# A change to a kernel

A Trainium2 kernel in raw Bass. Each change is traced through the code before it is run; then its result is given, and at the end why.

## The inputs

From the reference program:

~~~python
D_MODEL = 1024
BATCH = 1
SEQ = 512
DEPTH = 2
N_MIXERS = 3
BLOCK = 128
NORM_EPS = 1e-6
SB_HEADS = 16
SB_HEAD_DIM = 64
SB_WIDTH = SB_HEADS * SB_HEAD_DIM
MLA_HEADS = 8
MLA_NOPE_DIM = 128
MLA_ROPE_DIM = 64
MLA_QK_DIM = MLA_NOPE_DIM + MLA_ROPE_DIM
MLA_V_DIM = 128
MLA_Q_RANK = 256
MLA_KV_RANK = 128
MLA_WIDTH = MLA_HEADS * MLA_V_DIM
ROPE_THETA = 10000.0
SWA_HEADS = 16
SWA_KV_HEADS = 4
SWA_GROUP = SWA_HEADS // SWA_KV_HEADS
SWA_HEAD_DIM = 64
SWA_WINDOW = 128
SWA_WIDTH = SWA_HEADS * SWA_HEAD_DIM
HEAD_DIM = 64
D_FF = 4 * D_MODEL
Q_BLOCK = 128
A_HEADS = D_MODEL // (2 * HEAD_DIM)
IDX_HEADS = 4
DSA_TOPK = 256
B_HEADS = D_MODEL // (2 * HEAD_DIM)
B_KV_GROUPS = 2
CMP_BLOCK = 32
CMP_STRIDE = 16
CMP_HIDDEN = 256
SLC_BLOCK = 64
SLC_TOPN = 16
WINDOW = 512
C_HEADS = D_MODEL // (2 * HEAD_DIM)
EVEN_SPLITS = (A_HEADS * HEAD_DIM, HEAD_DIM, HEAD_DIM, IDX_HEADS * HEAD_DIM, HEAD_DIM, IDX_HEADS, B_HEADS * HEAD_DIM, 6 * B_KV_GROUPS * HEAD_DIM, 3 * B_HEADS)
def setup_inputs(seed=0):
    out = dict(first_inputs(seed))
    for name, value in second_inputs(seed + 1).items():
        if name != "x":
            out[name + "_2"] = value
    return out
def setup_inputs(seed=0):
    import zlib
    import numpy as np
    out = dict(_drawn_inputs(seed))
    spreads = {}
    factors = {'l0_norm': 3.201,
     'l1_norm': 8.0,
     'l1_q_a_norm': 8.0,
     'l1_kv_a_norm': 8.0,
     'l1_q_head_norm': 8.0,
     'l1_k_head_norm': 8.0,
     'even_cmp_pe_2': 64.0,
     'odd_lambda_2': 40.992,
     'odd_subln_g_2': 23.736,
     'mix_norm_g_2': 8.0,
     'mlp_norm_g_2': 64.0,
     'even_w_in_2': 8.0,
     'even_cmp_w1_2': 8.0,
     'even_cmp_w2_2': 8.0,
     'even_w_out_2': 8.0}
    for name, (base, spread) in spreads.items():
        noise = np.random.default_rng([zlib.crc32(name.encode()), seed]).standard_normal(out[name].shape)
        drawn = base * np.exp(spread * noise) if base else spread * noise
        out[name] = jnp.asarray(drawn.astype(out[name].dtype))
    for name, factor in factors.items():
        out[name] = (out[name] * factor).astype(out[name].dtype)
    return out
~~~

## The kernel

This version passes the check below. Parts that the changes do not touch are left out, as marked.

~~~python
import math
from contextlib import ExitStack
import numpy as np
import concourse.bass as bass
from concourse import mybir
F32 = mybir.dt.float32
FR = mybir.dt.float32r
BF16 = mybir.dt.bfloat16
ALU = mybir.AluOpType
ACT = mybir.ActivationFunctionType
AX = mybir.AxisListType
T = 512
NT = 4
DM = 1024
KT = 8
# ... lines 16 to 18 left out
BW = 1024
PACE = 3
NR, NS = 2, 3
# ... lines 22 to 40 left out
    def inc(self, sem, *keys):
        self.n[sem] = self.n.get(sem, 0) + 1
        for key in keys:
            assert self.table.get(key, (sem, self.n[sem])) == (sem, self.n[sem]), (key, sem)
            self.table[key] = (sem, self.n[sem])
        return self.sems.get(sem), 1
    def at(self, *key):
        if not self.sems:
            return None, 0
        sem, n = self.table[key]
        return self.sems[sem], n
    def dma(self, sem, n=1):
        self.n.setdefault(sem, 0)
        return self.sems.get(sem), 16 * n
# ... lines 55 to 57 left out
    def wait_ge(self, sem, n):
        if sem is None or self.seen.get(id(sem), 0) >= n:
            return
        self.seen[id(sem)] = n
        self.e.wait_ge(sem, n)
# ... lines 63 to 68 left out
class Turns:
# ... lines 70 to 73 left out
    def take(self, name, free):
        j = self.i % len(self.bufs)
        self.i += 1
        was, self.free[j] = self.free[j], free
        self.of[name] = j
        return self.bufs[j], was
    def __getitem__(self, name):
        return self.bufs[self.of.get(name, 0)]
class Banks:
# ... lines 83 to 86 left out
    def take(self, name, *free, of=range(8)):
        j = of[self.i % len(of)]
        self.i += 1
        return self.hold(name, j, *free)
    def hold(self, name, j, *free):
        was, self.free[j] = self.free[j], free
        self.of[name] = j
        return self.aps[j], was
# ... lines 95 to 97 left out
    def __init__(self, name, n, i, scale, rows, copy_on, pairs, bias, ok, v, first=True, before=None,
                 close=None, gate=None, after=None, fill=None):
        self.name, self.n, self.i, self.scale, self.rows, self.copy_on = name, n, i, scale, rows, copy_on
        self.pairs, self.bias, self.ok, self.v, self.first = pairs, bias, ok, v, first
        self.before, self.close, self.gate, self.after, self.fill = before, close, gate, after, fill
def program(nc, A, out):
    ctx = ExitStack()
    with ctx:
        def sb(name, shape, dt=F32):
            return ctx.enter_context(nc.sbuf_tensor(name, shape, dt))
        def alias(specs):
            with ExitStack() as c:
                return [c.enter_context(nc.sbuf_tensor(n, s, d)) for n, s, d in specs]
        X = sb("X", [128, KT, T])
        HH = sb("HH", [128, KT, T], FR)
        HL = sb("HL", [128, KT, T], FR)
        WRAW = [sb(f"WRAW{i}", [128, BW]) for i in range(NR)]
        WH = [sb(f"WH{i}", [128, BW], FR) for i in range(NS)]
        WL = [sb(f"WL{i}", [128, BW], FR) for i in range(NS)]
# ... lines 117 to 120 left out
        CF = sb("CF", [128, 640])
        CM = sb("CM", [128, 128])
        CB = sb("CB", [128, 128 * 3 + 1024], BF16)
        ROPE = sb("ROPE", [128, 2, T])
        GC = sb("GC", [128, GAIN_W])
        RS = sb("RS", [128, T])
        TMP = sb("TMP", [128, 4, T])
        EPSC = sb("EPSC", [128, 5])
        ACC = sb("ACC", [128, T])
        EHH, EHL = sb("EHH", [128, 2, 62], FR), sb("EHL", [128, 2, 62], FR)
# ... lines 131 to 140 stand in the diff
            ("mkn", [128, 8, T], F32), ("mkr", [128, 4, T], F32), ("mv", [128, NT, DM], F32)])
        mkpe, mksq = MORE[:, 0:T], MORE[:, T:2 * T]
        (eqa, eka, eqi, eki, eqb, eks, ekw, ekc, evc, enat, ebh, ebl, evh, evl, ekcT, evbd, esel, esc) = alias([
            ("eqa", [128, 4, T], F32), ("eka", [128, 2, T], FR), ("eqi", [128, 2, T], F32), ("eki", [128, T], F32),
# ... lines 145 to 149 left out
        EQ = alias([("under", [128, 25 * T + NT * 348], F32), ("EQ", [128, 7, T], FR)])[1]
        esum = MORE[0:62, 512:1024].rearrange("p (w n) -> p w n", w=2)
        EPC = MORE[:, 0:512].rearrange("p (i n) -> p i n", i=2)
        oraw, _, ov, OS, OX = alias([("oraw", [128, KT, T], F32), ("under_oraw", [128, KT, T], F32),
                                     ("ov", [128, NT, DM], F32), ("OS", [128, 12, T], FR), ("OX", [128, T], F32)])
        HIDH0, HIDL0, HIDH1, HIDL1 = alias([(f"HID{i}", [128, KT, T], FR) for i in range(4)])
        HID = [(HIDH0, HIDL0), (HIDH1, HIDL1)]
        og0 = alias([(n, [128, KT, T], FR) for n in ("OG0H", "OG0L")])
        og1 = alias([("under_h", [128, KT, T], F32), ("OG1H", [128, KT, T], FR), ("under_l", [128, 4, T], F32),
                     ("OG1L", [128, KT, T], FR)])[1::2]
        (EALL,) = alias([("EALL", [128, 25, T], FR)])
        og3 = alias([(n, [128, KT, T], FR) for n in ("OG3H", "OG3L")])
        OGH = [[og0[0][:, m, :] for m in range(8)], [og1[0][:, m, :] for m in range(8)],
               [EALL[:, m, :] for m in (0, 1, 2, 3, 9, 10, 11, 12)], [og3[0][:, m, :] for m in range(8)]]
        OGL = [[og0[1][:, m, :] for m in range(8)], [og1[1][:, m, :] for m in range(8)],
               [EALL[:, m, :] for m in (13, 14, 15, 16, 6, 7, 8, 23)], [og3[1][:, m, :] for m in range(8)]]
        BANK = [ctx.enter_context(nc.psum_tensor(f"BANK{i}", [128, T], F32)) for i in range(8)]
        ident, ones, _, _, rot = (CF[:, 128 * i:128 * i + 128] for i in range(5))
        ntri, nones = TRI[:, 0:128], TRI[:, 128:256]
        identb, mnat, mstick = (CB[:, 128 * i:128 * i + 128] for i in range(3))
        PCT = ekc[:, :, :]
        cmask = CB[:, 384:384 + 1024].rearrange("p (i h n) -> p i h n", i=NT, h=8)
        epsc, onec, nlam, subg, epsub = (EPSC[:, i:i + 1] for i in range(5))
        gates = enat[:, :, 324:348]
        halves = (slice(0, 64), slice(64, 128))
        tok = [slice(128 * i, 128 * i + 128) for i in range(NT)]
        scr = [SCR[:, 512 * i:512 * i + 512] for i in range(7)]
        def gain(name):
            a, n = GAIN[name]
            return GC[:, a:a + n]
        ev = Counts()
        inc, at, dma = ev.inc, ev.at, ev.dma
        banks = Banks([b[:, :] for b in BANK])
        stream = A["plan"]
        block = {key: b for b, (_, _, _, key) in enumerate(stream)}
# ... lines 185 to 187 left out
        def load(e, w, b):
            if b >= NR:
                w.wait_ge(*at("low", b - NR))
            name, i, width, _ = stream[b]
            e.dma_start(WRAW[b % NR][:, 0:width], A[name][i]).then_inc(*dma(f"s_w{b % NR}"))
        def split_high(e, w, b):
            if b >= len(stream):
                return
            n = stream[b][2]
            w.wait_ge(*dma(f"s_w{b % NR}", b // NR + 1))
            if b >= NS:
                w.wait_ge(*at("used", b - NS))
            e.activation(WH[b % NS][:, 0:n], WRAW[b % NR][:, 0:n], ACT.Copy).then_inc(*inc("s_high", ("high", b)))
        def split_low(e, w, b, pool):
            if b >= len(stream) or (b in on_pool) != pool:
                return
            n = stream[b][2]
            if b >= NS:
                w.wait_ge(*at("used", b - NS))
            w.wait_ge(*at("high", b))
            e.tensor_tensor(WL[b % NS][:, 0:n], WRAW[b % NR][:, 0:n], WH[b % NS][:, 0:n].bitcast(F32),
                            ALU.subtract).then_inc(*inc("s_low_pool" if pool else "s_low", ("low", b)))
        def after_block(name, m=0):
            return block[name, m] + NS
        def three(e, w, dst, sets, first=True, last=True):
            for i, (ah, al, bh, bl, need) in enumerate(sets):
                for key in need:
                    w.wait_ge(*at(*key))
                e.matmul(dst, ah, bh, start=first and i == 0, stop=False)
                e.matmul(dst, al, bh, start=False, stop=False)
                made = e.matmul(dst, ah, bl, start=False, stop=last and i == len(sets) - 1)
            return made
        def tile_t(e, w, name, m, hi, lo, need, kt=KT):
            per = BW // (128 * kt)
            b = block[name, m // per]
            wh, wl = (x[b % NS][:, 0:BW].rearrange("p (k n) -> p k n", k=kt) for x in (WH, WL))
# ... lines 224 to 231 left out
            made.then_inc(*inc("s_tile", ("tile", name, m), *ends))
        def tile_n(e, w, name, hi, lo, need, cols=256):
            bk = []
# ... lines 235 to 239 left out
            for half in range(2):
                b = block[name, half]
                wh, wl = (x[b % NS][:, 0:BW].rearrange("p (k n) -> p k n", k=4) for x in (WH, WL))
                w.wait_ge(*at("high", b))
                w.wait_ge(*at("low", b))
                for i in range(NT):
# ... lines 246 to 249 left out
                    if ends:
                        made.then_inc(*inc("s_tile", *ends))
        def h_hi(k):
            return HH[:, k, :]
        def h_lo(k):
            return HL[:, k, :]
        norms = ["l0", "l1", "mix0", "mlp0", "mix1", "mlp1", "fin"]
# ... lines 257 to 265 stand in the diff
            return lambda k: [("hh", g, k), ("hl", g, k)]
        def wait_x(w, g, k):
            if g == "l0":
                w.wait_ge(*dma(f"s_x{k // 2}"))
            else:
                w.wait_ge(*at(*x_ready[g](k)))
        def norm_act(e, w, g, k):
            n = norms.index(g)
            wait_x(w, g, k)
            if n and k == 0:
                w.wait_ge(*at(*h_free[g]))
            e.activation(HH[:, k, :], X[:, k, :], ACT.Copy, scale=gain(g)[:, k:k + 1]).then_inc(
                *inc("s_hh", ("hh", g, k)))
            squares_act(e, w, g, k)
        def squares_act(e, w, g, k):
            n = norms.index(g)
            if k == 0:
# ... lines 283 to 286 left out
                e.activation(ACC[:, :], X[:, 0, :], ACT.Square).then_inc(*inc("s_square", ("square", g, 0)))
            else:
                if k > 2:
                    w.wait_ge(*at("acc", g, k - 2))
                e.activation(TMP[:, 2 + k % 2, :], X[:, k, :], ACT.Square).then_inc(
# ... lines 292 to 306 left out
        def factor_pe(e, w, g, of=range(8)):
# ... lines 308 to 314 left out
            if g in rn_of:
# ... lines 316 to 318 left out
                for i in range(NT):
                    made = e.matmul(bank[:, i:i + 1], ACC[:, tok[i]], ones[:, 0:1], start=True, stop=True,
                                    skip_group_check=True)
                made.then_inc(*inc("s_sum", ("token sum", g)))
        def factor_act(e, w, g):
# ... lines 324 to 336 left out
        def factor_vec(e, w, g):
            s = TMP[:, 1, :]
            w.wait_ge(*at("sum", g))
            e.tensor_scalar(s, banks["sum", g], 1.0 / DM, EPS, ALU.mult, ALU.add).then_inc(*inc("s_newton", ("mean", g)))
            if g in rn_of:
                w.wait_ge(*at("token sum", g))
                e.tensor_scalar(RN2[:, :], banks["token sum", g][:, 0:NT], 1.0 / DM, EPS, ALU.mult, ALU.add).then_inc(
                    *inc("s_newton", ("token mean", g)))
            w.wait_ge(*at("mean", g))
            w.wait_ge(*at("guess", g))
            newton(e, w, g, "newton", s, RS[:, :], "rs")
# ... lines 348 to 356 left out
        def token_factor_vec(e, w, g):
            w.wait_ge(*at("token mean", g))
            w.wait_ge(*at("token guess", g))
            newton(e, w, g, "token newton", RN2[:, :], RN[:, :], "rn")
# ... lines 361 to 378 left out
        def by_rs(e, w, name, m, dst, *need):
            w.wait_ge(*at("tile", name, m))
            for key in need:
                w.wait_ge(*at(*key))
            e.tensor_tensor(dst, banks[name, m], RS[:, :], ALU.mult).then_inc(*inc("s_evac", ("evac", name, m)))
        def by_rn(e, w, name, i, dst, width=256):
            w.wait_ge(*at("tile", name, i))
            e.tensor_scalar(dst, banks[name, i][:, 0:width], RN[:, i:i + 1], None, ALU.mult).then_inc(
                *inc("s_evac", ("evac", name, i)))
        cst = A["consts"]
        def start_sync(e, w):
            e.dma_start(GC[:, :], A["gains"]).then_inc(*dma("s_gains"))
            for c in range(4):
                e.dma_start(X[:, 2 * c:2 * c + 2, :].rearrange("p k t -> p (k t)"),
                            A["x"][:, 1024 * c:1024 * c + 1024]).then_inc(*dma(f"s_x{c}"))
            for b in range(NR):
                load(e, w, b)
            e.dma_start(CF[:, :], cst[:, 0:640]).then_inc(*dma("s_cf"))
            e.dma_start(ROPE[:, :, :].rearrange("p k t -> p (k t)"), cst[:, 1920:2944]).then_inc(*dma("s_rope"))
            e.dma_start(SCR[:, 0:1280], cst[:, 640:1920]).then_inc(*dma("s_masks"))
        def start_vec(e, w):
# ... lines 400 to 403 left out
            w.wait_ge(*dma("s_gains"))
        def start_act(e, w):
            w.wait_ge(*at("eps", 2))
            w.wait_ge(*dma("s_gains"))
            e.preload_act_table_set("natural_log_exp_and_others")
        def masks_vec(e, w):
            w.wait_ge(*dma("s_cf"))
            e.tensor_copy(CB[:, 0:128], CF[:, 0:128]).then_inc(*inc("s_const", ("const", 0)))
            w.wait_ge(*dma("s_masks"))
# ... lines 413 to 434 stand in the diff
                sets(m, range(KT - 1))
            for m in range(first):
                sets(m, [KT - 1])
            for m in range(first, 8):
                sets(m, range(KT))
        size = [512, 384, 256, 128]
        place = [(0, 0), (1, 0), (2, 0), (1, 384)]
        col = [0, 512, 1024, 896]
        widths = [512, 512, 256]
        cuts = [slice(0, 512), slice(512, 1024), slice(1024, 1280)]
# ... lines 445 to 648 stand in the diff
        p_buf = [scr[6], MORE[:, 0:512], MORE[:, 512:1024]]
        def scores_pe(e, w, L, u, un):
            bank, was = banks.hold((L, "sc", u), u % 4, ("exp", L, u))
            for k in was:
# ... lines 653 to 659 left out
        def max_vec(e, w, L, u, un):
            w.wait_ge(*at("scores", L, u))
            e.tensor_reduce(stat(u, 0), banks[L, "sc", u][:, 0:un.n], AX.X, ALU.max).then_inc(
                *inc("s_max", ("row max", L, u)))
            w.wait_ge(*at("row max", L, u))
            e.tensor_scalar(stat(u, 1), stat(u, 0), -un.scale, None, ALU.mult).then_inc(*inc("s_max", ("max", L, u)))
# ... lines 666 to 719 left out
        def l1_tensor(e, w):
            need = need_h("l1")
# ... lines 722 to 725 left out
            tile_t(e, w, "m_g", 0, h_hi, h_lo, need)
# ... lines 727 to 734 left out
            tile_t(e, w, "m_g", 1, h_hi, h_lo, need)
# ... lines 736 to 757 left out
                    made.then_inc(*inc("s_tile", ("tile", "m_v", 2 * i + half), *[("used", b)] * (2 * i + half == 7)))
# ... lines 759 to 773 left out
                tile_t(e, w, "m_g", m, h_hi, h_lo, need)
# ... lines 775 to 954 left out
        def og_high(e, w, L, layer, h):
            w.wait_ge(*at("gated", L, h))
            e.activation(OGH[layer][h], TMP[:, h % 2, :], ACT.Copy).then_inc(*inc("s_og_hi", ("og hi", layer, h)))
# ... lines 958 to 1060 left out
                made.then_inc(*inc("s_tile", ("compressed", which, q), ("used", b)))
# ... lines 1062 to 1079 left out
                made.then_inc(*inc("s_tile", ("second", which), ("used", b)))
# ... lines 1081 to 1143 left out
            tile_n_hooked(e, w, "e_n", h_hi, h_lo, need, last_hook)
# ... lines 1145 to 1168 left out
        def tile_n_hooked(e, w, name, hi, lo, need, hook, cols=256):
# ... lines 1170 to 1186 left out
                        made.then_inc(*inc("s_tile", *ends))
# ... lines 1188 to 1698 left out
                                made.then_inc(*inc("s_tile", ("tile", name, m), ("used", b)))
# ... lines 1700 to 1715 left out
                                    made.then_inc(*inc("s_tile", *ends))
# ... lines 1717 to 1722 left out
            def values(u):
                h, i = u // 4, u % 4
                if i == 0:
                    _, was = banks.hold(("o out", h), 3 + h % 2, ("o raw", h))
                    for key in was:
                        w.wait_ge(*at(*key))
                    w.wait_ge(*at("evac", ("o_v", h // 2), 3))
                w.wait_ge(*at("o copied", u))
                for j in range(i + 1):
                    made = e.matmul(banks["o out", h][:, tok[i]], ov[:, j, 128 * h:128 * h + 128],
                                    p_buf[u % 3][:, tok[j]], start=j == 0, stop=j == i, skip_group_check=True)
                made.then_inc(*inc("s_values", ("o values", u)))
# ... lines 1735 to 1979 left out
        def l3_gpsimd(e, w):
# ... lines 1981 to 1983 left out
            def low(s):
                name, h = o_slots[s]
                w.wait_ge(*at("o high", s))
                if h > 2:
                    w.wait_ge(*at("o scored", 4 * (h - 3) + 3, 1))
                e.tensor_tensor(o_plane(s, 1), o_tmp(s), o_plane(s, 0).bitcast(F32), ALU.subtract).then_inc(
                    *inc("s_o_low", ("o low", s)))
            def join(u):
# ... lines 1992 to 1997 left out
                e.tensor_tensor(x, x, y, ALU.add).then_inc(*inc("s_join", ("o joined", u)))
# ... lines 1999 to 2003 left out
            for step in range(O_STEPS):
# ... lines 2005 to 2012 left out
                if h is not None:
                    w.wait_ge(*at("og hi", 3, h))
                    e.tensor_tensor(OGL[3][h], OX[:, :], OGH[3][h].bitcast(F32), ALU.subtract).then_inc(
                        *inc("s_og_lo", ("og lo", 3, h)))
        end_pool = (2, 5)
        def end_tensor(e, w):
            factor_pe(e, w, "fin")
        def end_scalar(e, w):
            for k in range(KT):
                split_high(e, w, after_block(("dn", 1, 3), k))
# ... lines 2023 to 2029 stand in the diff
            e.activation(RS[:, :], banks["sum", "fin"], ACT.Ln, bias=epsc, scale=1.0 / DM).then_inc(
                *inc("s_root", ("root", "fin")))
            w.wait_ge(*at("root", "fin"))
            e.activation(RS[:, :], RS[:, :], ACT.Exp, scale=-0.5).then_inc(*inc("s_root", ("rs", "fin")))
# ... lines 2034 to 2040 stand in the diff
                add_x(e, w, ("dn", 1, 3), m)
                split_low(e, w, after_block(("dn", 1, 3), m), False)
                squares_vec(e, w, "fin", m)
            for k in range(KT):
                if k not in end_pool:
                    result(e, w, k)
        def end_gpsimd(e, w):
            for k in end_pool:
                result(e, w, k)
# ... lines 2050 to 2056 stand in the diff
            w = Waits(e)
            start_sync(e, w)
            for b in range(NR, len(stream)):
                load(e, w, b)
                if b == block["m_o", 7] + NS + NR:
# ... lines 2062 to 2103 left out
        ev.restart({name: ctx.enter_context(nc.semaphore(name)) for name in ev.n})
# ... lines 2105 to 2112 left out
def rows(w):
    k, n = w.shape
    return w.reshape(k // 128, 128, n).transpose(1, 0, 2)
def blocks(w):
    r = rows(w)
    cols = BW // r.shape[1]
    return [np.ascontiguousarray(r[:, :, c:c + cols]).reshape(128, -1) for c in range(0, w.shape[1], cols)]
def blocks_n(w, cols=256):
    out = []
    for c in range(0, w.shape[1], cols):
        for k in (0, 512):
            out.append(np.ascontiguousarray(rows(w[k:k + 512, c:c + cols])).reshape(128, -1))
    return out
# ... lines 2126 to 2149 left out
    for f, at in ((fa, 1920), (fb, 2944)):
# ... lines 2151 to 2154 left out
def lay_out(d):
    d = {k: np.asarray(v) for k, v in d.items()}
    cat = np.concatenate
    arrays, plan = {}, []
    def add(name, parts, keys):
        assert len(parts) == len(keys), name
        arrays[name] = np.stack(parts)
        return [(name, i, p.shape[1], key) for i, (p, key) in enumerate(zip(parts, keys))]
    def tiles(name, n=8):
        return [(name, m) for m in range(n)]
# ... lines 2165 to 2172 stand in the diff
    gate = blocks(w[:, 448:1472])
    plan += add("w1", latent + gate[0:2], tiles("m_lat", 4) + tiles("m_g", 2))
    uq = d["l1_w_uq"].reshape(256, 8, 192)
    ukv = d["l1_w_ukv"].reshape(128, 8, 256)
    plan += add("w1u", blocks(cat([uq[:, :, 0:128].reshape(256, 1024), uq[:, :, 128:192].reshape(256, 512)], 1)) +
# ... lines 2178 to 2219 left out
    parts, keys = [], []
# ... lines 2221 to 2226 left out
    def col(v):
# ... lines 2228 to 2232 left out
    parts = [col(d["l0_norm"]), col(d["l1_norm"]), col(d["l1_q_a_norm"]), col(d["l1_kv_a_norm"]),
# ... lines 2234 to 2248 left out
    arrays, plan = lay_out(inputs)
# ... lines 2250 to 2254 left out
~~~

## The check

Each version is built for the chip and then run in the instruction-level simulator with its race detector on. The run must end, and the outputs must be finite and agree with the reference within bounds. A version can fail by a data race, a semaphore race, a deadlock, NaN or inf, wrong values, a read of memory that it has not written, or a refusal by the build. The simulator fills memory that was never written with NaN and refuses most reads of bytes that still belong to an earlier tile.

## Change 1, to the kernel above

~~~diff
--- before.py
+++ after.py
@@ -131,10 +131,10 @@
         RN = sb("RN", [128, NT])
         RN2 = sb("RN2", [128, NT])
         TRI = sb("TRI", [128, 256], FR)
-        l0q, l0k, l0v, l0g, LS, LH0, LH1 = alias(
-            [(n, [128, KT, T], F32) for n in ("l0q", "l0k")] +
-            [("l0v", [128, NT, DM], F32), ("l0g", [128, KT, T], F32), ("LS", [128, 6, T], FR),
-             ("LH0", [128, 1280], FR), ("LH1", [128, 1280], FR)])
+        l0g, _, l0v, L0P, LH0, LH1 = alias(
+            [("l0g", [128, KT, T], F32), ("under_og", [128, KT, T], F32), ("l0v", [128, NT, DM], F32),
+             ("L0P", [128, 8, T], FR), ("LH0", [128, 2, 1280], FR), ("LH1", [128, 2, 1280], FR)])
+        (yout,) = alias([("yout", [128, KT, T], F32)])
         MORE = sb("MORE", [128, 2 * T])
         (mlg, mqn, mqr, mkn, mkr, mv) = alias([
             ("mlg", [128, KT, T], F32), ("mqn", [128, 8, T], F32), ("mqr", [128, 4, T], F32),
@@ -257,9 +257,9 @@
         x_ready = {"l0": lambda k: None, "l1": lambda k: ("evac", "l0o", k), "mix0": lambda k: ("evac", "m_o", k),
                    "mlp0": lambda k: ("evac", "e_o", k), "mix1": lambda k: ("evac", ("dn", 0, 3), k),
                    "mlp1": lambda k: ("evac", "o_o", k), "fin": lambda k: ("evac", ("dn", 1, 3), k)}
-        h_free = {"l1": ("tile", "l0g", 7), "mix0": ("tile", "m_g", 7), "mlp0": ("tile", "e_n", 3),
+        h_free = {"l1": ("tile", "l0k", 7), "mix0": ("tile", "m_g", 7), "mlp0": ("tile", "e_n", 3),
                   "mix1": ("tile", ("up", 0, 3), 7), "mlp1": ("tile", ("o_v", 3), 3)}
-        rs_free = {"l1": ("evac", "l0g", 7), "mix0": ("evac", "m_g", 7), "mlp0": ("evac", ("e", 19), 0),
+        rs_free = {"l1": ("evac", "l0k", 7), "mix0": ("evac", "m_g", 7), "mlp0": ("evac", ("e", 19), 0),
                    "mix1": ("evac", ("up", 0, 3), 7), "mlp1": ("evac", "o_k", 7), "fin": ("evac", ("up", 1, 3), 7)}
         rn_of = ("l0", "mix0", "mix1")
         def need_h(g):
@@ -413,22 +413,28 @@
             e.tensor_copy(CB[:, 128:128 * 3 + 1024], SCR[:, 0:1280]).then_inc(*inc("s_const", ("const", 1)))
             e.tensor_copy(CM[:, :], SCR[:, 0:128]).then_inc(*inc("s_const", ("const", 2)))
             e.tensor_copy(TRI[:, :], CF[:, 256:512]).then_inc(*inc("s_const", ("const", 3)))
+        def out_sets(e, w, name, layer, m, ks, bank=None):
+            b = block[name, m]
+            wh, wl = (x[b % NS][:, 0:BW].rearrange("p (k n) -> p k n", k=KT) for x in (WH, WL))
+            w.wait_ge(*at("high", b))
+            w.wait_ge(*at("low", b))
+            if ks[0] == 0:
+                if bank is None:
+                    _, was = banks.take((name, m), ("evac", name, m))
+                else:
+                    _, was = banks.hold((name, m), bank, ("evac", name, m))
+                for key in was:
+                    w.wait_ge(*at(*key))
+            for k in ks:
+                made = three(e, w, banks[name, m],
+                             [(wh[:, k, :], wl[:, k, :], OGH[layer][k], OGL[layer][k],
+                               [("og hi", layer, k), ("og lo", layer, k)])], k == 0, k == KT - 1)
+                if k == KT - 1:
+                    made.then_inc(*inc("s_tile", ("tile", name, m), ("used", b)))
         def out_tiles(e, w, name, layer, first=0, between=None):
             def sets(m, ks):
-                b = block[name, m]
-                wh, wl = (x[b % NS][:, 0:BW].rearrange("p (k n) -> p k n", k=KT) for x in (WH, WL))
-                w.wait_ge(*at("high", b))
-                w.wait_ge(*at("low", b))
-                if ks[0] == 0:
-                    _, was = banks.take((name, m), ("evac", name, m))
-                    for key in was:
-                        w.wait_ge(*at(*key))
                 for k in ks:
-                    made = three(e, w, banks[name, m],
-                                 [(wh[:, k, :], wl[:, k, :], OGH[layer][k], OGL[layer][k],
-                                   [("og hi", layer, k), ("og lo", layer, k)])], k == 0, k == KT - 1)
-                    if k == KT - 1:
-                        made.then_inc(*inc("s_tile", ("tile", name, m), ("used", b)))
+                    out_sets(e, w, name, layer, m, [k])
                     if between and (m, k) in between:
                         between[m, k]()
             for m in range(first):
@@ -445,204 +451,247 @@
         l0_buf = [SCR[:, 1280 * i:1280 * i + 1280] for i in range(3)]
         def l0_bank(h, k):
             return BANK[3 * (h % 2) + k]
+        def l0_plane(m, i):
+            return L0P[:, 4 * (m % 2) + i, :]
+        l0_first = [("l0q", 0), ("l0k", 0), ("l0q", 1)]
+        l0_beside = [[("l0k", m + 1)] * (m < 7) + [("l0q", m + 2)] * (m < 6) for m in range(8)]
         def l0_tensor(e, w):
             need = need_h("l0")
-            for name in ("l0q", "l0k"):
-                for m in range(8):
-                    tile_t(e, w, name, m, h_hi, h_lo, need)
-                    if name == "l0q" and m == 0:
-                        factor_pe(e, w, "l0")
+            for m in range(8):
+                tile_t(e, w, "l0g", m, h_hi, h_lo, need)
+                if m == 0:
+                    factor_pe(e, w, "l0")
             for b in range(4):
                 tile_n(e, w, ("l0v", b), h_hi, h_lo, need)
-            for m in range(8):
-                tile_t(e, w, "l0g", m, h_hi, h_lo, need)
-            for j in range(8):
-                _, was = banks.hold(("l0 attention", j), j)
+            for name, m in l0_first:
+                tile_t(e, w, name, m, h_hi, h_lo, need)
+            w.wait_ge(*at("const", 3))
+            def linear(name, m):
+                b = block[name, m]
+                wh, wl = (x[b % NS][:, 0:BW].rearrange("p (k n) -> p k n", k=KT) for x in (WH, WL))
+                bank, was = banks.hold((name, m), 7, ("evac", name, m))
+                w.wait_ge(*at("high", b))
+                w.wait_ge(*at("low", b))
                 for key in was:
                     w.wait_ge(*at(*key))
-            w.wait_ge(*at("const", 3))
-            for step in range(18):
-                if step < 16:
-                    h = step
-                    S = LS[:, 3 * (h % 2):3 * (h % 2) + 3, :]
-                    w.wait_ge(*at("parts", h))
+                for k in range(KT):
+                    made = three(e, w, bank, [(wh[:, k, :], wl[:, k, :], HH[:, k, :], HL[:, k, :], need(k))],
+                                 k == 0, k == KT - 1)
+                    if k == KT - 1:
+                        made.then_inc(*inc("s_tile", ("tile", name, m), ("used", b)))
+                    yield
+            def logits(m):
+                for h in (2 * m, 2 * m + 1):
+                    for k in range(3):
+                        _, was = banks.hold(("z", h, k), 3 * (h % 2) + k, ("weigh", h, k))
+                        for key in was:
+                            w.wait_ge(*at(*key))
+                w.wait_ge(*at("l0 low", "l0q", m))
+                w.wait_ge(*at("l0 low", "l0k", m))
+                for j in (0, 1, 3, 2):
+                    bk, c0 = place[j]
+                    for x, y in ((0, 0), (1, 0), (0, 1)):
+                        for b in range(2):
+                            e.matmul(l0_bank(b, bk)[:, c0:c0 + size[j]], l0_plane(m, 2 + y)[halves[b], tok[j]],
+                                     l0_plane(m, x)[halves[b], 128 * j:T], start=(j != 3 and x == y), stop=False,
+                                     skip_group_check=True)
+                for b in range(2):
                     for j in (0, 1, 3, 2):
                         bk, c0 = place[j]
-                        if h > 1:
-                            w.wait_ge(*at("weigh", h - 2, bk))
-                        for x in (1, 2):
-                            e.matmul(l0_bank(h, bk)[:, c0:c0 + size[j]], S[:, x, tok[j]], S[:, 0, 128 * j:T],
-                                     start=(j != 3 and x == 1), stop=False, skip_group_check=True)
-                        e.matmul(l0_bank(h, bk)[:, c0:c0 + 128], identb, mstick, start=False, stop=False,
-                                 skip_group_check=True).then_inc(*inc("s_z", ("z", h, j)))
-                if 0 <= step - 1 < 16:
-                    h = step - 1
-                    w.wait_ge(*at("fail low", h))
-                    for j in (0, 1, 3, 2):
-                        bk, c0 = place[j]
-                        for jj in range(j, NT):
-                            for nlf in (LH0, LH1):
-                                made = e.matmul(
-                                    l0_bank(h, bk)[:, c0 + 128 * (jj - j):c0 + size[j]], ntri if jj == j else nones,
-                                    nlf[:, col[jj]:col[jj] + size[jj]], start=False,
-                                    stop=(jj == NT - 1 and nlf is LH1), skip_group_check=True)
-                    made.then_inc(*inc("s_sums", ("sums", h)))
-                if 0 <= step - 2 < 16:
-                    h = step - 2
-                    m, rows = h // 2, halves[h % 2]
-                    o = BANK[6 + m % 2]
-                    if h % 2 == 0 and m > 1:
-                        w.wait_ge(*at("gated", m - 2))
-                    w.wait_ge(*at("weigh", h, 2))
-                    for j in range(NT):
-                        made = e.matmul(o[rows, 128 * j:T], l0v[:, j, 64 * h:64 * h + 64],
+                        e.matmul(l0_bank(b, bk)[:, c0:c0 + 128], identb, mstick, start=False, stop=False,
+                                 skip_group_check=True).then_inc(*inc("s_z", ("z", 2 * m + b, j)))
+            def sums(h):
+                w.wait_ge(*at("fail low", h))
+                for j in (0, 1, 3, 2):
+                    bk, c0 = place[j]
+                    for jj in range(j, NT):
+                        for x, nlf in enumerate((LH0, LH1)):
+                            made = e.matmul(
+                                l0_bank(h, bk)[:, c0 + 128 * (jj - j):c0 + size[j]], ntri if jj == j else nones,
+                                nlf[:, h % 2, col[jj]:col[jj] + size[jj]], start=False, stop=(jj == NT - 1 and x == 1),
+                                skip_group_check=True)
+                made.then_inc(*inc("s_sums", ("sums", h)))
+            def values(m):
+                o, was = banks.hold(("l0 out", m), 6, ("gated", m))
+                for key in was:
+                    w.wait_ge(*at(*key))
+                w.wait_ge(*at("weigh", 2 * m + 1, 2))
+                for j in range(NT):
+                    for h in (2 * m, 2 * m + 1):
+                        made = e.matmul(o[halves[h % 2], 128 * j:T], l0v[:, j, 64 * h:64 * h + 64],
                                         l0_buf[h % 3][:, col[j]:col[j] + size[j]], start=(j == 0),
                                         stop=(j == NT - 1), skip_group_check=True)
-                    made.then_inc(*inc("s_o", ("o", h)))
-            for j in range(6):
-                banks.hold(("l0 attention", j), j, ("weigh", 14 + j // 3, 2))
-            for j in range(2):
-                banks.hold(("l0 attention", 6 + j), 6 + j, ("gated", 6 + j))
-            out_tiles(e, w, "l0o", 0)
+                made.then_inc(*inc("s_o", ("o", m)))
+            for m in range(8):
+                logits(m)
+                if m:
+                    values(m - 1)
+                tiles = [linear(*t) for t in l0_beside[m]] + [iter(())] * 2
+                if m == 7:
+                    out_sets(e, w, "l0o", 0, 0, range(0, 6), 7)
+                for _ in range(8):
+                    next(tiles[0], None)
+                sums(2 * m)
+                if m == 7:
+                    out_sets(e, w, "l0o", 0, 0, range(6, 7))
+                for _ in range(4):
+                    next(tiles[1], None)
+                sums(2 * m + 1)
+                for _ in range(4):
+                    next(tiles[1], None)
+            out_sets(e, w, "l0o", 0, 1, range(0, 7), 0)
+            values(7)
+            out_sets(e, w, "l0o", 0, 2, range(0, 7), 1)
+            for m in range(3):
+                out_sets(e, w, "l0o", 0, m, [7])
+            for m in range(3, 8):
+                out_sets(e, w, "l0o", 0, m, range(8))
         def l0_vector(e, w):
             for k in range(KT):
                 norm_vec(e, w, "l0", k)
             for b in range(NS):
                 split_low(e, w, b, False)
-            for name, dst, scale in (("l0q", l0q, 0.125), ("l0k", l0k, 1.0)):
-                for m in range(8):
-                    if name == "l0q" and m == 0:
-                        factor_vec(e, w, "l0")
-                        token_factor_vec(e, w, "l0")
-                    w.wait_ge(*at("tile", name, m))
-                    e.scalar_tensor_tensor(out=dst[:, m, :], in0=banks[name, m], scalar=scale, in1=RS[:, :],
-                                           op0=ALU.mult, op1=ALU.mult).then_inc(*inc("s_evac", ("evac", name, m)))
-                    split_low(e, w, after_block(name, m), False)
+            for m in range(8):
+                if m == 0:
+                    factor_vec(e, w, "l0")
+                by_rs(e, w, "l0g", m, l0g[:, m, :])
+                if m == 0:
+                    token_factor_vec(e, w, "l0")
+                split_low(e, w, after_block("l0g", m), False)
             masks_vec(e, w)
             for b in range(4):
                 split_low(e, w, after_block(("l0v", b), 0), False)
                 for i in range(NT):
                     by_rn(e, w, ("l0v", b), i, l0v[:, i, 256 * b:256 * b + 256])
                 split_low(e, w, after_block(("l0v", b), 1), False)
-            for m in range(8):
-                by_rs(e, w, "l0g", m, l0g[:, m, :])
-                split_low(e, w, after_block("l0g", m), False)
-            def parts_high(h):
-                p, m = halves[h % 2], h // 2
-                S = LS[:, 3 * (h % 2):3 * (h % 2) + 3, :]
-                w.wait_ge(*at("evac", "l0k", 7))
-                if h > 1:
-                    w.wait_ge(*at("z", h - 2, 2))
-                e.tensor_copy(S[p, 0, :], l0q[p, m, :]).then_inc(*inc("s_parts", ("part", h, 0)))
-                e.tensor_copy(S[p, 1, :], l0k[p, m, :]).then_inc(*inc("s_parts", ("part", h, 1)))
-            def parts_low(h):
-                p, o, m = halves[h % 2], halves[1 - h % 2], h // 2
-                S = LS[:, 3 * (h % 2):3 * (h % 2) + 3, :]
-                w.wait_ge(*at("part", h, 1))
-                e.tensor_tensor(S[o, 0, :], l0q[p, m, :], S[p, 0, :].bitcast(F32), ALU.subtract).then_inc(
-                    *inc("s_parts", ("part", h, 2)))
-                e.tensor_copy(S[o, 2, :], S[p, 1, :].bitcast(F32)).then_inc(*inc("s_parts", ("part", h, 3)))
-                e.tensor_tensor(S[o, 1, :], l0k[p, m, :], S[p, 1, :].bitcast(F32), ALU.subtract).then_inc(
-                    *inc("s_parts", ("part", h, 4)))
-                w.wait_ge(*at("part", h, 4))
-                e.tensor_copy(S[p, 2, :], S[o, 1, :].bitcast(F32)).then_inc(*inc("s_parts", ("parts", h)))
+            def taken(name, m):
+                q = name == "l0q"
+                t = TMP[:, 2 + (not q), :]
+                w.wait_ge(*at("tile", name, m))
+                if m:
+                    w.wait_ge(*at("l0 low", name, m - 1))
+                e.scalar_tensor_tensor(out=t, in0=banks[name, m], scalar=0.125 if q else 1.0, in1=RS[:, :], op0=ALU.mult,
+                                       op1=ALU.mult).then_inc(*inc("s_evac", ("evac", name, m)))
+                w.wait_ge(*at("evac", name, m))
+                if m > 1:
+                    w.wait_ge(*at("z", 2 * m - 3, 2))
+                e.tensor_copy(l0_plane(m, 0 if q else 2), t).then_inc(*inc("s_l0_high", ("l0 high", name, m)))
+                split_low(e, w, after_block(name, m), False)
+            def fails(h):
+                v = l0_buf[h % 3]
+                for k in range(3):
+                    c = cuts[k]
+                    w.wait_ge(*at("fail", h, k))
+                    e.scalar_tensor_tensor(out=v[:, c], in0=l0_bank(h, k)[:, 0:widths[k]], scalar=0.0, in1=v[:, c],
+                                           op0=ALU.max, op1=ALU.add).then_inc(*inc("s_fail", ("log fail", h, k)))
+                    w.wait_ge(*at("log fail", h, k))
+                    if h > 1:
+                        w.wait_ge(*at("sums", h - 2))
+                    e.tensor_copy(LH0[:, h % 2, c], v[:, c]).then_inc(*inc("s_fail", ("fail high", h, k)))
             def gated(m):
-                w.wait_ge(*at("o", 2 * m + 1))
+                w.wait_ge(*at("o", m))
                 if m == 0:
                     w.wait_ge(*at("silu", 7))
                 if m > 1:
                     w.wait_ge(*at("og lo", 0, m - 2))
-                e.tensor_tensor(TMP[:, m % 2, :], BANK[6 + m % 2][:, :], l0g[:, m, :], ALU.mult).then_inc(
+                e.tensor_tensor(TMP[:, m % 2, :], BANK[6][:, :], l0g[:, m, :], ALU.mult).then_inc(
                     *inc("s_gated", ("gated", m)))
-            for h in range(2):
-                parts_high(h)
-                parts_low(h)
-            for step in range(20):
-                if 2 <= step + 1 < 16:
-                    parts_low(step + 1)
-                if 4 <= step < 20 and step % 2 == 0:
-                    gated((step - 4) // 2)
-                if step < 16:
-                    h = step
-                    v = l0_buf[h % 3]
-                    for k in range(3):
-                        c = cuts[k]
-                        w.wait_ge(*at("fail", h, k))
-                        e.scalar_tensor_tensor(out=v[:, c], in0=l0_bank(h, k)[:, 0:widths[k]], scalar=0.0, in1=v[:, c],
-                                               op0=ALU.max, op1=ALU.add).then_inc(*inc("s_fail", ("log fail", h, k)))
-                        w.wait_ge(*at("log fail", h, k))
-                        if h:
-                            w.wait_ge(*at("sums", h - 1))
-                        e.tensor_copy(LH0[:, c], v[:, c]).then_inc(*inc("s_fail", ("fail high", h, k)))
-                    if step + 2 < 16:
-                        parts_high(step + 2)
+            for name, m in l0_first:
+                taken(name, m)
+            for m in range(8):
+                fails(2 * m)
+                if m:
+                    gated(m - 1)
+                fails(2 * m + 1)
+                for t in l0_beside[m]:
+                    taken(*t)
+            gated(7)
             close_vec(e, w, "l0o", "l1")
         def l0_scalar(e, w):
             for k in range(KT):
                 norm_act(e, w, "l0", k)
             for b in range(NS):
                 split_high(e, w, b)
-            for name in ("l0q", "l0k"):
-                for m in range(8):
-                    if name == "l0q" and m == 0:
-                        factor_act(e, w, "l0")
-                    split_high(e, w, after_block(name, m))
-            for b in range(4):
-                split_high(e, w, after_block(("l0v", b), 0))
-                split_high(e, w, after_block(("l0v", b), 1))
             for m in range(8):
+                if m == 0:
+                    factor_act(e, w, "l0")
                 w.wait_ge(*at("evac", "l0g", m))
                 e.activation(l0g[:, m, :], l0g[:, m, :], ACT.Silu).then_inc(*inc("s_silu", ("silu", m)))
                 split_high(e, w, after_block("l0g", m))
             e.preload_act_table_set("natural_log_exp_and_others")
-            def og_high(m):
+            for b in range(4):
+                split_high(e, w, after_block(("l0v", b), 0))
+                split_high(e, w, after_block(("l0v", b), 1))
+            for name, m in l0_first:
+                split_high(e, w, after_block(name, m))
+            def soft(h):
+                v = l0_buf[h % 3]
+                if h > 2:
+                    w.wait_ge(*at("o", (h - 3) // 2))
+                if h == 0:
+                    w.wait_ge(*at("const", 2))
+                for k in range(3):
+                    w.wait_ge(*at("z", h, (0, 3, 2)[k]))
+                    e.activation(v[:, cuts[k]], l0_bank(h, k)[:, 0:widths[k]], ACT.Abs).then_inc(
+                        *inc("s_soft", ("abs", h, k)))
+                w.wait_ge(*at("abs", h, 2))
+                e.activation(v, v, ACT.Exp, scale=-1.0).then_inc(*inc("s_soft", ("soft", h)))
+                w.wait_ge(*at("soft", h))
+                for k in range(3):
+                    e.activation(v[:, cuts[k]], v[:, cuts[k]], ACT.Ln, bias=onec).then_inc(
+                        *inc("s_soft", ("fail", h, k)))
+            def weigh(h):
+                w.wait_ge(*at("sums", h))
+                for k in range(3):
+                    e.activation(l0_buf[h % 3][:, cuts[k]], l0_bank(h, k)[:, 0:widths[k]], ACT.Exp).then_inc(
+                        *inc("s_weigh", ("weigh", h, k)))
+            def og_zero(m):
                 w.wait_ge(*at("gated", m))
                 e.activation(OGH[0][m], TMP[:, m % 2, :], ACT.Copy).then_inc(*inc("s_og_hi", ("og hi", 0, m)))
-            for step in range(20):
-                if 5 <= step and step % 2:
-                    og_high((step - 5) // 2)
-                if step < 16:
-                    h = step
-                    v = l0_buf[h % 3]
-                    if h > 2:
-                        w.wait_ge(*at("o", h - 3))
-                    if h == 0:
-                        w.wait_ge(*at("const", 2))
-                    for k in range(3):
-                        w.wait_ge(*at("z", h, (0, 3, 2)[k]))
-                        e.activation(v[:, cuts[k]], l0_bank(h, k)[:, 0:widths[k]], ACT.Abs).then_inc(
-                            *inc("s_soft", ("abs", h, k)))
-                    w.wait_ge(*at("abs", h, 2))
-                    e.activation(v, v, ACT.Exp, scale=-1.0).then_inc(*inc("s_soft", ("soft", h)))
-                    w.wait_ge(*at("soft", h))
-                    for k in range(3):
-                        e.activation(v[:, cuts[k]], v[:, cuts[k]], ACT.Ln, bias=onec).then_inc(
-                            *inc("s_soft", ("fail", h, k)))
-                if 0 <= step - 1 < 16:
-                    h = step - 1
-                    w.wait_ge(*at("sums", h))
-                    for k in range(3):
-                        e.activation(l0_buf[h % 3][:, cuts[k]], l0_bank(h, k)[:, 0:widths[k]], ACT.Exp).then_inc(
-                            *inc("s_weigh", ("weigh", h, k)))
+            for m in range(8):
+                soft(2 * m)
+                soft(2 * m + 1)
+                if m:
+                    og_zero(m - 1)
+                beside = l0_beside[m]
+                if len(beside) > 0:
+                    split_high(e, w, after_block(*beside[0]))
+                weigh(2 * m)
+                weigh(2 * m + 1)
+                if len(beside) > 1:
+                    split_high(e, w, after_block(*beside[1]))
+            og_zero(7)
             close_act(e, w, "l0o", "l1")
         def l0_gpsimd(e, w):
-            for step in range(20):
-                if 5 <= step and step % 2:
-                    m = (step - 5) // 2
-                    w.wait_ge(*at("gated", m))
-                    w.wait_ge(*at("og hi", 0, m))
-                    e.tensor_tensor(OGL[0][m], TMP[:, m % 2, :], OGH[0][m].bitcast(F32), ALU.subtract).then_inc(
-                        *inc("s_og_lo", ("og lo", 0, m)))
-                if step < 16:
-                    h = step
-                    v = l0_buf[h % 3]
-                    for k in range(3):
-                        c = cuts[k]
-                        w.wait_ge(*at("fail high", h, k))
-                        if h:
-                            w.wait_ge(*at("sums", h - 1))
-                        e.tensor_tensor(LH1[:, c], v[:, c], LH0[:, c].bitcast(F32), ALU.subtract).then_inc(
-                            *inc("s_fail_lo", ("fail low", h) if k == 2 else ("fail low", h, k)))
+            def low(name, m):
+                q = name == "l0q"
+                w.wait_ge(*at("l0 high", name, m))
+                e.tensor_tensor(l0_plane(m, 1 if q else 3), TMP[:, 2 + (not q), :],
+                                l0_plane(m, 0 if q else 2).bitcast(F32), ALU.subtract).then_inc(
+                    *inc("s_l0_low", ("l0 low", name, m)))
+            def fail_low(h):
+                for k in range(3):
+                    c = cuts[k]
+                    w.wait_ge(*at("fail high", h, k))
+                    if h > 1:
+                        w.wait_ge(*at("sums", h - 2))
+                    e.tensor_tensor(LH1[:, h % 2, c], l0_buf[h % 3][:, c], LH0[:, h % 2, c].bitcast(F32),
+                                    ALU.subtract).then_inc(
+                        *inc("s_fail_lo", ("fail low", h) if k == 2 else ("fail low", h, k)))
+            def og_low_zero(m):
+                w.wait_ge(*at("og hi", 0, m))
+                e.tensor_tensor(OGL[0][m], TMP[:, m % 2, :], OGH[0][m].bitcast(F32), ALU.subtract).then_inc(
+                    *inc("s_og_lo", ("og lo", 0, m)))
+            for t in l0_first:
+                low(*t)
+            for m in range(8):
+                fail_low(2 * m)
+                fail_low(2 * m + 1)
+                if m:
+                    og_low_zero(m - 1)
+                for t in l0_beside[m]:
+                    low(*t)
+            og_low_zero(7)
         def stat(u, i):
             return ST[:, (4 * u + i) % 512:(4 * u + i) % 512 + 1]
         e_buf = scr[0:6]
@@ -2023,7 +2072,7 @@
                 wait_x(w, "fin", k)
                 squares_act(e, w, "fin", k)
                 w.wait_ge(*at("tile", ("dn", 1, 2), 7))
-                e.activation(l0q[:, k, :], X[:, k, :], ACT.Copy, scale=gain("fin")[:, k:k + 1]).then_inc(
+                e.activation(yout[:, k, :], X[:, k, :], ACT.Copy, scale=gain("fin")[:, k:k + 1]).then_inc(
                     *inc("s_gained", ("gained", k)))
             w.wait_ge(*at("sum", "fin"))
             w.wait_ge(*at(*rs_free["fin"]))
@@ -2034,7 +2083,7 @@
         def result(e, w, k):
             w.wait_ge(*at("rs", "fin"))
             w.wait_ge(*at("gained", k))
-            e.tensor_tensor(l0q[:, k, :], l0q[:, k, :], RS[:, :], ALU.mult).then_inc(
+            e.tensor_tensor(yout[:, k, :], yout[:, k, :], RS[:, :], ALU.mult).then_inc(
                 *inc("s_result_pool" if k in end_pool else "s_result", ("result", k)))
         def end_vector(e, w):
             for m in range(8):
@@ -2050,7 +2099,7 @@
         def end_sync(e, w):
             for k in (0, 1, 2, 3, 4, 6, 5, 7):
                 w.wait_ge(*at("result", k))
-                e.dma_start(out[k], l0q[:, k, :]).then_inc(*dma(f"s_out{k}"))
+                e.dma_start(out[k], yout[:, k, :]).then_inc(*dma(f"s_out{k}"))
             for k in range(KT):
                 w.wait_ge(*dma(f"s_out{k}"))
         def sync(e):
@@ -2165,8 +2214,9 @@
     def both(*names):
         return [(name, half) for name in names for half in range(2)]
     w = d["l0_w_in"]
-    plan += add("w0", blocks(w[:, 0:2048]) + blocks_n(w[:, 2048:3072]) + blocks(w[:, 3072:4096]),
-                tiles("l0q") + tiles("l0k") + both(*[("l0v", b) for b in range(4)]) + tiles("l0g"))
+    q, k = blocks(w[:, 0:1024]), blocks(w[:, 1024:2048])
+    plan += add("w0", blocks(w[:, 3072:4096]) + blocks_n(w[:, 2048:3072]) + [x for m in range(8) for x in (q[m], k[m])],
+                tiles("l0g") + both(*[("l0v", b) for b in range(4)]) + [(n, m) for m in range(8) for n in ("l0q", "l0k")])
     plan += add("w0o", blocks(d["l0_w_out"]), tiles("l0o"))
     w = d["l1_w_in"]
     latent = blocks(cat([w[:, 0:384], w[:, 384:448], w[:, 384:448]], 1))
~~~

### Trace

1. The hunks in order.
- Layer-0 aliases: out go `l0q`, `l0k`, `LS`. In come `l0g`, `under_og`, `l0v`, `L0P` (8 FR planes), doubled `LH0`/`LH1`, and `yout` alone.
- `h_free`, `rs_free` for `l1`: moved from `l0g` 7 to `l0k` 7.
- `out_sets`: split out of `out_tiles`, with an optional fixed bank.
- Layer-0 tensor, vector, scalar and gpsimd queues: rewritten. Banks 0-5 hold logits, 6 holds output, 7 holds linear tiles; semaphores `s_l0_high`, `s_l0_low`; `o` counted per pair.
- End: `l0q` becomes `yout`.
- `lay_out`: block order is now gate, v, then q and k in turn.

2. Stream order. l0g takes blocks 0-7, l0v 8-15, q0 16, k0 17, q1 18, k1 19, and so on to q7 30, k7 31, l0o 32-39. `l0_first` takes 16, 17, 18. `l0_beside[0]` is k1, q2 (19, 20), `[6]` is k7 (31), `[7]` is empty. The splits add NS = 3, so k7 prepares block 34. Blocks 32, 33, 34 fill the three slots while l0o 0, 1, 2 stay open. The orders agree.

3. Do the logits begin correctly in PSUM? For j = 0, 1, 2 the product `x == y` is (0,0) and starts. Piece j = 3 sits in bank 1 (or 4) at 384 and is issued after j = 1 has started that bank, so its cleared bits make it overwrite. The three products are kh·qh, kh·ql, kl·qh. Pair members write 0-2 and 3-5, so the two 64-row tiles never target one bank. The later `identb` products are full height and follow in the TensorE queue.

4. Plane reuse. `taken(name, m)` writes set m % 2 after `("z", 2 * m - 3, 2)`, the last logit increment of pair m-2. For m = 2 that is head 1, for m = 7 head 11. The low plane follows `l0 high`. TMP 2 and 3 are rewritten after `l0 low` of m-1. Closed.

5. LH and buffer reuse. `fails(h)` waits for `("sums", h - 2)`, which used LH0[:, h % 2]; `fail_low` does the same for LH1. `soft(3)` writes buffer 0 after `o` 0; head 15 waits for `o` 6, which covers head 12. The waits match the three buffers.

6. Can the queues lock? At m = 1, PE issues logits 2 and 3, then `values(0)`, which needs weigh 1. ScalarE issued weigh 1 in iteration 0. `soft(3)` then gets `o` 0. PE's k2 tile needs the evac of q2, which VectorE does at the end of iteration 0. The q3 tile needs the evac of k2, after `fails(3)`, which needs sums 1, already issued. At m = 7 `out_sets(..., range(0, 6), 7)` needs og 0-5, made through iteration 6; plane 6 needs gated 6, after `fails(14)`, which of the sums needs only sums 12. No cycle appears. Values 7 needs weigh 15, independent of the output blocks before it.

7. Output banks: tiles 0, 1, 2 hold 7, 0, 1, whose earlier holders wait on q/k evac and weigh 14. Later tiles take by rotation, and each `was` is waited for. Bank 6 is guarded by `gated`.

8. Does RS reach its first reader? `factor_vec` ends in `newton(... RS[:, :], "rs")`, and `by_rs(e, w, "l0g", 0, ...)` now follows directly; formerly `token_factor_vec` stood between. `by_rs` waits only for the tile here. PSUM and VectorE's queue order do not make a same-engine read safe: the Trainium skill's VectorE page says its DRAIN does not cover read-after-write. The body and closing waits of `newton` are left out, so this stays open.

9. Addresses. `alias` enters its tensors and leaves its own stack, releasing them. Call the base B. The printed order is the layer-0 alias, the `yout` alias, then `MORE = sb(...)`, persistent and 4 KiB per partition. So MORE takes B..B+4K, and later aliases start at B+4K. In layer 0, from B: `l0g` 0-16K, `under_og` 16-32K, `l0v` 32-48K, `L0P` 48-64K, LH0 64-74K, LH1 74-84K. The sum is 84K against 86K before, so room is no concern.

10. Where is OG0? `og0` comes after MORE, so `OG0H` is 4-20K and `OG0L` 20-36K. Plane m of OG0H begins at 4K + 2K·m; plane m of l0g begins at 2K·m. So `OGH[0][m]` lies on `l0g[:, m + 2, :]`. Is that gate plane dead by then?

11. The old code under this layout: OGH[0][m] lay on l0q plane m+2, used by heads 2m+4 and 2m+5. `parts_low(step + 1)` at step 2m+4 finished head 2m+5 just before `gated(m)`. That agrees with the 4K offset and was safe.

12. The new code: `og_zero(0)` runs `e.activation(OGH[0][0], TMP[:, 0, :], ACT.Copy)` in ScalarE's iteration 1, filling 4K-6K, which is l0g plane 2. `gated(2)` is in VectorE's iteration 3 and first waits for `("og lo", 0, 0)`, itself after `og hi` 0. So it reads, as its gate, the finished head output of pair 0. The middle trip `gated(4)` reads l0g plane 4 = OG0H[2], after `og lo` 2. The last, `gated(7)`, reads plane 7 = OG0H[5], after `og lo` 5. Planes 0 and 1 alone survive.

13. Is this a race? The wait on `og lo` m-2 orders overwrite before read on every schedule. The bytes are written and finite, so neither a race nor NaN arises from them. Pairs 2 to 7 are gated by other pairs' outputs, and l0o gets wrong sums in all channels.

14. OG0L[6] covers l0v[:, 0, 0:512], heads 0-7, long finished. OG0L[7] comes after `gated(7)`, behind `values(7)`. `yout` keeps l0q's old place at B and is written after `("tile", ("dn", 1, 2), 7)`. Both are closed.

15. Weighing. The overlap in step 12 is certain given stack release of the aliases, and the waits make it deterministic. The RS read in step 8 is a possible race resting on unseen lines and ranks below. The forecast is finite but wrong values, coming from `l0g` lying beneath `OG0H` shifted by two planes.

Verdict before the run: it gives wrong values (chance of passing: 14 in 100).

### Result

The version read memory that it had not written, or went out of bounds.

~~~text
RuntimeError: Attempt to read data for sbuf tensor l0g (id: 37) accessed memory that's potentially conflicting with
  - OG0H (line 110, 
~~~

## Trying a fix

Step 12 found this fault. The message names the read tensor, `l0g` (id 37), and the conflicting one, `OG0H`; the text is cut inside "(line 110, ". Step 10's two-plane shift must vanish: `l0g` has to start 4K above B, so that output m lands on gate plane m, already used by `gated(m)`. Moving padding does this without enlarging the alias.

~~~diff
--- before.py
+++ after.py
@@ -132,6 +132,7 @@
         RN2 = sb("RN2", [128, NT])
         TRI = sb("TRI", [128, 256], FR)
-        l0g, _, l0v, L0P, LH0, LH1 = alias(
-            [("l0g", [128, KT, T], F32), ("under_og", [128, KT, T], F32), ("l0v", [128, NT, DM], F32),
+        _, l0g, _, l0v, L0P, LH0, LH1 = alias(
+            [("under_more", [128, 2, T], F32), ("l0g", [128, KT, T], F32),
+             ("under_og", [128, 6, T], F32), ("l0v", [128, NT, DM], F32),
              ("L0P", [128, 8, T], FR), ("LH0", [128, 2, 1280], FR), ("LH1", [128, 2, 1280], FR)])
         (yout,) = alias([("yout", [128, KT, T], F32)])
~~~

`l0g` takes 4-20K, exactly under `OG0H`, and `og_zero(m)` overwrites plane m only after `gated(m)` read it. The pad at 20-32K keeps `l0v` at 32K, so `OG0L` 6 and 7 still meet only finished value columns. The total stays 84K, and `yout` stays at B. What may still show is the RS read of step 8, which rests on the left-out end of `newton`, or a wait in other left-out lines. Chance of passing: 80 in 100.

The patched version passed the check.

The pass confirms that moving `l0g` 4K up cures the fault. The 84K total, the waits and the queue orders of the change stay as they were, so nothing is given up, and the printed lines show no other place to mend. Step 8's read of `RS` was accepted unchanged, and the patched version was not run on a chip.

## Why change 1 failed

The deciding rule is the check's own: most reads of bytes that still belong to an earlier tile are refused. A wait that orders the overwrite before the read removes the race but not the refusal. That the refused read is the one in `gated(2)` is likely; it is the first read through the old name that the waits place after an overwrite.

Before the change these addresses lay on `l0q`, whose planes were already consumed. A chip would be harmed (not run): pairs 2 to 7 would be gated by the stored outputs of pairs 0 to 5, an order the waits force.

The trace in hindsight. Steps 9, 10 and 12 reach the real overlap, and their addresses recount correctly. Step 13 stops short. Its sentence "The bytes are written and finite, so neither a race nor NaN arises from them." holds as far as it goes, but the step went from there to wrong sums without testing the case against the check's own rule, so it missed that the run stops before any output is compared. Step 15 ranked only wrong values and a possible race, and never weighed the refused read.

The code that step 8 questions, reading `RS` in `by_rs` straight after `factor_vec`, stands unchanged in the patched version. The simulator accepted it there, with its race detector on; the trace rightly left it open.

To carry over. When a change moves a buffer among overlapping aliases, compute byte offsets plane by plane, including persistent buffers allocated between them, and check that each old plane's last read is ordered before the overwrite. Where a read through the old name does follow the overwrite, with no new write through that name in between, this simulator refuses most such reads before values are compared.
